# A change to a kernel

A Trainium2 kernel in raw Bass. Each change is traced through the code before it is run; then its result is given, and at the end why.

## The inputs

From the reference program:

~~~python
D_MODEL = 1024
BATCH = 1
SEQ = 1024
DEPTH = 1
DEC_BATCH = 8
DEC_SEQ = 1
PAST_LEN = 2048
PAGE_SIZE = 128
H_A = 8
HD_A = 64
D_A = H_A * HD_A
D_LORA_W = 64
D_LORA_A = 64
D_LORA_G = 128
GN_EPS = 64e-5
H_Q = 8
H_KV = 2
G_Q = H_Q // H_KV
HD_B = 64
D_B = H_Q * HD_B
WINDOW = 128
ATTN_BLOCK = 128
N_KEYS = 128
N_EXPERTS = N_KEYS * N_KEYS
PEER_HEADS = 8
PEER_DKEY = 256
PEER_HALF = PEER_DKEY // 2
PEER_TOPK = 16
PEER_BLOCK = 128
OFF_R = 0
OFF_K = OFF_R + D_A
OFF_V = OFF_K + D_A
OFF_WD = OFF_V + D_A
OFF_AD = OFF_WD + D_LORA_W
OFF_GD = OFF_AD + D_LORA_A
SHIFT_W = OFF_GD + D_LORA_G
OFF_Q = SHIFT_W
OFF_KB = OFF_Q + D_B
OFF_VB = OFF_KB + H_KV * HD_B
OFF_GA = OFF_VB + H_KV * HD_B
OFF_GB = OFF_GA + D_MODEL
D_IN = OFF_GB + D_MODEL
N_MOD = 6
LN_EPS = 1e-5
DEEPNORM_ALPHA = (2.0 * DEPTH) ** 0.25
DEEPNORM_BETA = (8.0 * DEPTH) ** -0.25
NEG_INF = -1e30
kernel_name = 'rwkv7_swa_sink_peer_deepnorm_step'
~~~

The reference program's inputs, by name, type and shape:

~~~text
x_prompt: float32 [1, 1024, 1024]
x_sample: float32 [8, 1, 1024]
state_wkv: float32 [1, 8, 8, 64, 64]
state_shift: float32 [1, 8, 1792]
cache_k_win: float32 [1, 8, 128, 2, 64]
cache_v_win: float32 [1, 8, 128, 2, 64]
c_prompt: float32 [1, 1024]
c_sample: float32 [8, 1024]
ln_in_g: float32 [1024]
ln_in_b: float32 [1024]
w_ada: float32 [1, 1024, 6144]
b_ada: float32 [1, 6144]
w_in: float32 [1, 1024, 4608]
mu_shift: float32 [1, 1792]
rwkv_w0: float32 [1, 512]
rwkv_w2: float32 [1, 64, 512]
rwkv_a0: float32 [1, 512]
rwkv_a2: float32 [1, 64, 512]
rwkv_g2: float32 [1, 128, 512]
rwkv_k_k: float32 [1, 512]
rwkv_k_a: float32 [1, 512]
rwkv_r_k: float32 [1, 8, 64]
rwkv_gn_g: float32 [1, 512]
rwkv_gn_b: float32 [1, 512]
attn_sinks: float32 [1, 8]
w_pa: float32 [1, 512, 1024]
w_pb: float32 [1, 512, 1024]
w_o: float32 [1, 1024, 1024]
ln1_g: float32 [1, 1024]
ln1_b: float32 [1, 1024]
peer_wq: float32 [1, 1024, 2048]
peer_sub_keys: float32 [1, 2, 128, 128]
peer_u: float32 [1, 16384, 1024]
peer_v: float32 [1, 16384, 1024]
ln2_g: float32 [1, 1024]
ln2_b: float32 [1, 1024]
~~~

## The kernel

This version passes the check below. Parts that the changes do not touch are left out, as marked.

~~~python
from contextlib import ExitStack
import concourse.bass as bass
from concourse import mybir
F32 = mybir.dt.float32
F32R = mybir.dt.float32r
BF16 = mybir.dt.bfloat16
U32 = mybir.dt.uint32
ALU = mybir.AluOpType
ACT = mybir.ActivationFunctionType
AX_X = mybir.AxisListType.X
P = 128
D = 1024
KD = D // P
TP = 1024
NS = 8
T = TP + NS
NT = 3
TN = T // NT
HD = 64
NP = 4
NMOD = 48
# ... lines 22 to 24 left out
ALPHA = 2.0 ** 0.25
LN_EPS = 1e-5
GN_EPS = 64e-5
WIN = 128
NB = TP // WIN
NEG = -1e30
NH = 8
TOPK = 16
NKEY = 128
# ... lines 34 to 37 left out
    at = 0
# ... lines 39 to 47 left out
NVEC = _layout(VEC, [("ln_in_g", 8), ("ln_in_b", 8), ("ln_1_g", 8), ("ln_1_b", 8), ("ln_2_g", 8), ("ln_2_b", 8),
                     ("b_ada", NMOD), ("mu", 14), ("w0", 4), ("a0", 4), ("k_k", 4), ("k_a", 4), ("r_k", 4),
                     ("gn_g", 4), ("gn_b", 4)])
SH_M, SC_M, GT_M, SH_F, SC_F, GT_F = (8 * i for i in range(6))
# ... lines 52 to 66 left out
def kernel_program(nc, io):
    with ExitStack() as top:
        def sb(stack, name, shape, dt=F32):
            return stack.enter_context(nc.sbuf_tensor(name, shape, dt))
        def pb(stack, name, shape, dt=F32):
            return stack.enter_context(nc.psum_tensor(name, shape, dt))
        def sm(stack, *names):
            sems = [nc.alloc_semaphore(n) for n in names]
# ... lines 75 to 79 left out
        def sems(stack, *names):
            out = [nc.alloc_semaphore(n) for n in names]
            nc.all_engine_barrier()
            stack.callback(nc.clear_and_free_semaphores, out)
            return out
        consts = sb(top, "consts", [P, NCONST])
        vecs = sb(top, "vecs", [P, NVEC])
        mod = sb(top, "mod", [P, NMOD, 1 + NS])
        env = dict(nc=nc, io=io, sb=sb, pb=pb, sm=sm, sems=sems, consts=consts, vecs=vecs, mod=mod)
# ... lines 89 to 113 left out
        del env["x"], env["h"]
        with ExitStack() as pr:
            for n in ("dh", "dl"):
                env[n] = sb(pr, n, [P, KD, TDN], F32R)
            peer_queries(**env)
            env["sparse"] = Sparse(nc, io, sb, pb, sems, pr, consts)
# ... lines 120 to 128 stand in the diff
def vec(vecs, name, k=None):
    at, n = VEC[name]
    return vecs[:, at:at + n] if k is None else vecs[:, at + k:at + k + 1]
ADA = 256
ADA_FIRST = 8
ADA_REST = NMOD // 2 - ADA_FIRST
class Ada:
    def __init__(self, nc, sb, pb, sems, ph, consts, vecs, mod, c, slab, slots, first, count, tag):
        self.nc, self.consts, self.vecs, self.mod, self.c = nc, consts, vecs, mod, c
# ... lines 138 to 142 left out
        self.cleared, self.summed, self.row_ready, self.turned, self.biased = sems(
            ph, *(f"{n}_{tag}" for n in ("row_cleared", "slab_summed", "ada_row_ready", "ada_row_turned", "ada_biased")))
    def load(self, sp, io, n):
        if n >= self.slots:
            sp.wait_ge(self.summed, n - self.slots + 1)
        sp.dma_start(self.slab[:, n % self.slots], io["w_ada"][n + self.first]).then_inc(self.loaded[n % self.slots], 16)
# ... lines 149 to 163 left out
    def turn(self, pe, n):
# ... lines 165 to 169 left out
    def rows(self, act, n):
# ... lines 171 to 174 left out
    def bias(self, dve, scale_at):
        V = self.nc.vector
        at, size = 2 * self.first, 2 * self.count
# ... lines 178 to 185 left out
def modulation_and_input(nc, io, sb, pb, sm, sems, consts, vecs, mod, x, h, c, **_):
    with ExitStack() as ph:
# ... lines 188 to 192 left out
        x_loaded = (x0, x1, x2)
# ... lines 194 to 208 left out
                    sp.dma_start(io["x_saved"][:, :, t * TN:(t + 1) * TN], norm.tile(t)).then_inc(x_stored, 16)
# ... lines 210 to 234 left out
            def _(dve):
                ada.clear(dve)
                dve.wait_ge(sig_ready, 1)
                nc.vector.tensor_tensor(c[:], c[:], c_sig[:], ALU.mult).then_inc(silu_ready, 1)
                dve.wait_ge(small_loaded, 32)
                norm.centre(dve)
                link = Chain(dve, norm.chain)
                norm.scale_tile(dve, link, 0)
                norm.scale_tile(dve, link, 1)
                ada.bias(dve, SC_M)
                norm.scale_tile(dve, link, 2)
                dve.wait_ge(ada.biased, 2)
                norm.modulate_samples(dve, mod, h, SC_M, SH_M)
# ... lines 248 to 268 left out
class Norm:
    def __init__(self, nc, sb, pb, sm, ph, consts, vecs, x, name):
        self.nc, self.consts, self.vecs, self.x, self.name = nc, consts, vecs, x, name
        self.mean = sb(ph, f"mean_{name}", [P, NT, TN])
        self.rstd = sb(ph, f"rstd_{name}", [P, NT, TN])
        self.square = sb(ph, f"square_{name}", [P, NT, KD, TN])
# ... lines 275 to 282 left out
    def sums(self, out, src):
        for k in range(KD):
            mm = self.nc.tensor.matmul(out[:, 0:TN], col(self.consts, "mean"), src[:, k], start=k == 0, stop=k == KD - 1)
        return mm
    def sum_mean(self, pe, t):
        if t >= 2:
            pe.wait_ge(self.mean_ready, t)
        self.sums(self.mean_ps[t % 2], self.tile(t)).then_inc(self.mean_summed, 1)
# ... lines 291 to 301 left out
    def root(self, act, t):
        act.wait_ge(self.var_summed, t + 2)
        self.nc.scalar.activation(self.rstd[:, t], self.var_ps[t % 2][:, 0:TN], ACT.Sqrt,
                                  bias=col(self.consts, "ln_eps")).then_inc(self.std_ready, 1)
# ... lines 306 to 310 left out
    def scale_tile(self, dve, link, t):
        V = self.nc.vector
# ... lines 313 to 315 left out
        for k in range(KD):
            xk = self.tile(t)[:, k]
            V.tensor_scalar(xk, xk, vec(self.vecs, f"ln_{self.name}_g", k), vec(self.vecs, f"ln_{self.name}_b", k),
                            ALU.mult, ALU.add).then_inc(self.scaled, 1)
    def modulate_prompt(self, act, mod, h, sc, sh):
        for t in range(NT):
            tok = slice(t * TN, min((t + 1) * TN, TP))
            act.wait_ge(self.scaled, (t + 1) * KD + 1)
            for k in range(KD):
                self.nc.scalar.activation(h[:, k, tok], self.x[:, k, tok], ACT.Identity, scale=mod[:, sc + k, 0:1],
                                          bias=mod[:, sh + k, 0:1]).then_inc(self.modulated, 1)
    def modulate_samples(self, dve, mod, h, sc, sh):
        link = Chain(dve, self.modulated_samples)
        V = self.nc.vector
# ... lines 330 to 332 left out
def layernorm(nc, io, sb, pb, sm, consts, vecs, mod, x, name, h=None, modulate=None, out=None, **_):
    with ExitStack() as ph:
        norm = Norm(nc, sb, pb, sm, ph, consts, vecs, x, name)
        stored, = sm(ph, f"stored_{name}")
        with nc.Block() as block:
            @block.tensor
            def _(pe):
                for t in range(NT):
                    norm.sum_mean(pe, t)
                for t in range(NT):
                    norm.sum_square(pe, t)
            @block.scalar
            def _(act):
                for t in range(NT):
                    norm.copy(act, t)
                for t in range(NT):
                    norm.square_tile(act, t)
                for t in range(NT):
                    norm.root(act, t)
                if modulate:
                    norm.modulate_prompt(act, mod, h, *modulate)
            @block.vector
            def _(dve):
                norm.centre(dve)
                link = Chain(dve, norm.chain)
                for t in range(NT):
                    norm.scale_tile(dve, link, t)
                if modulate:
                    norm.modulate_samples(dve, mod, h, *modulate)
            @block.sync
            def _(sp):
                for t in range(NT):
                    tok = slice(t * TN, (t + 1) * TN)
                    sp.wait_ge(norm.scaled, (t + 1) * KD + 1)
                    sp.dma_start((io["x_saved"] if out is None else out)[:, :, tok], norm.tile(t)).then_inc(stored, 16)
                    if modulate:
                        sp.wait_ge(norm.modulated, (t + 1) * KD + 1)
                        if t == NT - 1:
                            sp.wait_ge(norm.modulated_samples, 3)
                        sp.dma_start(io["h_saved"][:, :, tok], h[:, :, tok]).then_inc(stored, 16)
                sp.wait_ge(stored, NT * (32 if modulate else 16) + 1)
def rwkv_inputs(nc, io, sb, pb, sems, consts, vecs, x, h, ya, ob, kt, kh, bh, vt, sgd, pc, ws, **_):
# ... lines 375 to 389 left out
    with ExitStack() as ph:
        w = sb(ph, "w", [P, 3, KD, P])
        w_small = sb(ph, "w_small", [P, NP, P])
        before = sb(ph, "before", [P, 14, NS])
# ... lines 394 to 410 left out
        with nc.Block() as block:
            @block.sync
            def _(sp):
                def load(n):
                    if n >= 3:
                        sp.wait_ge(projected, n - 2)
                    sp.dma_start(w[:, n % 3], io["w_in"][n]).then_inc(w_loaded[n % 3], 16)
# ... lines 418 to 506 left out
            def _(pool):
                for q in range(3):
                    for s in range(2):
                        nc.gpsimd.memset(raw[s][q][:, 0:1], 0.0).then_inc(edges_ready, 1)
# ... lines 511 to 570 left out
        self.nc, self.io, self.h, self.first = nc, io, h, first
# ... lines 572 to 574 left out
        self.loaded, self.summed, self.taken, self.stored = sm(
            ph, *(f"side_{n}_{tag}" for n in ("loaded", "summed", "taken", "stored")))
    def load(self, sp, n):
        sp.wait_ge(self.summed, n * NT + 1)
        sp.dma_start(self.w[:], self.io["w_side"][bass.ds(n + self.first, 1)].rearrange("o p k n -> p (o k) n"))\
            .then_inc(self.loaded, 16)
# ... lines 581 to 593 left out
        for at in products:
# ... lines 595 to 608 left out
def rwkv_scan(nc, io, sb, pb, sm, consts, x, h, ya, kt, kh, bh, vt, pc, **_):
    NL = len(LEVELS)
    with ExitStack() as ph:
        room = x[:].rearrange("p k n -> p (k n)")
        at = [0]
# ... lines 614 to 852 left out
            def _(sp):
                side.transfer(sp, NC)
                sp.wait_ge(state_ready, NC + 2)
                sp.dma_start(io["wkv_prompt_out"], state).then_inc(saved, 16)
                sp.wait_ge(saved, 17)
# ... lines 858 to 861 left out
        state, part, part2 = (room[:, q * n_state:(q + 1) * n_state].rearrange("p (a b c) -> p a b c", a=NP, b=NS)
                              for q in range(3))
        sum_ps = pb(ph, "sum_ps", [P, NP, NS, HD])
        spread_ps = pb(ph, "spread_ps", [P, NP, NS, HD])
        loaded, part_ready, summed, used, state_ready, chain, stored = sm(
            ph, "state_loaded", "part_ready", "part_summed", "sums_used", "new_state", "samples_chain", "new_state_stored")
# ... lines 868 to 872 left out
            def _(sp):
                sp.dma_start(state, io["state_wkv"]).then_inc(loaded, 16)
                sp.wait_ge(state_ready, 2)
                sp.dma_start(io["wkv_sample_out"], state).then_inc(stored, 16)
                sp.wait_ge(stored, 17)
            @block.tensor
            def _(pe):
                for n, (src, out) in enumerate(((part, sum_ps), (part2, spread_ps), (part, sum_ps))):
                    pe.wait_ge(part_ready, n + 2)
                    for p in range(NP):
                        mm = nc.tensor.matmul(out[:, p].rearrange("p a b -> p (a b)"), col(consts, "headsum"),
                                              src[:, p].rearrange("p a b -> p (a b)"), start=True, stop=True)
                    mm.then_inc(summed, 1)
# ... lines 886 to 906 left out
        square, rstd = ([sb(ph, f"gn_{what}{q}", [P, NT, TN]) for q in range(2)] for what in ("square", "rstd"))
# ... lines 908 to 918 left out
            def _(sp):
                sp.dma_start(g2[:], io["g2"]).then_inc(g2_loaded, 16)
                for n in range(ADA_REST):
                    ada.load(sp, io, n)
# ... lines 923 to 1005 left out
            bias = sb(ph, "bias", [P, 2, NH * 2 * WIN])
# ... lines 1007 to 1028 left out
                def _(sp):
                    sp.dma_start(qkv[:, NP:], io["side_saved"][:, NP:6]).then_inc(kv_loaded, 16)
                    sp.dma_start(qkv[:, 0:NP], io["side_saved"][:, 0:NP]).then_inc(q_loaded, 16)
                    sp.dma_start(bias[:], io["att_bias"]).then_inc(loaded, 16)
                    sp.dma_start(sinks[:], io["sinks"]).then_inc(loaded, 16)
                    sp.wait_ge(kv_loaded, 17)
                    sp.dma_start(io["k_win_prompt_out"], qkv[:, 4, TP - WIN:TP]).then_inc(kv_stored, 16)
                    sp.dma_start(io["v_win_prompt_out"], qkv[:, 5, TP - WIN:TP]).then_inc(kv_stored, 16)
                    side.transfer(sp, LEFT)
                    sp.wait_ge(kv_stored, 33)
# ... lines 1039 to 1069 left out
                            mm = nc.tensor.transpose(pt_ps[:, b, 0], vt[:, (4 * r + b) * P:(4 * r + b + 1) * P], col(consts, "ident"))
# ... lines 1071 to 1108 left out
                            mm = nc.tensor.transpose(ot_ps[:, c], o[:, c].rearrange("p a b -> p (a b)"), col(consts, "ident"))
# ... lines 1110 to 1222 left out
                    nc.tensor.transpose(v_ps[:], vt[:, TP:T], col(consts, "ident")).then_inc(pe_step, 1)
                    pe.wait_ge(dve_step, 5)
                    pe.wait_ge(act_step, 2)
                    nc.tensor.transpose(s_ps[:, 0:WIN], s_t[:].rearrange(flat), col(consts, "ident"))
# ... lines 1227 to 1229 left out
                    nc.tensor.transpose(pt_ps[:], s[:, 0:WIN], col(consts, "ident")[0:64, 0:64]).then_inc(pe_step, 1)
                    nc.tensor.transpose(row_ps[:], s[:, WIN:], col(consts, "ident")[0:64, 0:64]).then_inc(pe_step, 1)
# ... lines 1232 to 1287 left out
        gate = sb(ph, "gate", [P, 2, 2, T])
        part = sb(ph, "merge_part", [P, 2, 2, TN])
# ... lines 1290 to 1295 left out
        w_loaded, g_loaded = (w0_loaded, w1_loaded), (g0_loaded, g1_loaded)
# ... lines 1297 to 1299 left out
            def _(sp):
                with sp.Fori(0, KD // TURN) as i:
                    for m in range(TURN):
                        s = m % 2
                        sp.wait_ge(w_free, i * TURN + m + 2)
                        sp.dma_start(w[:, s].rearrange("p q k n -> p (q k n)"), io["w_merge"][bass.ds(i * TURN + m, 1)].rearrange("o p k n -> p (o k n)"))\
                            .then_inc(w_loaded[s], 16)
                        sp.dma_start(gate[:, s], io["side_saved"][:, bass.ds(i * (2 * TURN) + (2 * m + 6), 2), :])\
                            .then_inc(g_loaded[s], 16)
                sp.dma_start(x[:], io["x_saved"]).then_inc(x_back, 16)
                sp.wait_ge(x_back, 17)
# ... lines 1311 to 1325 left out
            def _(act):
                with act.Fori(0, KD // TURN) as i:
                    for m in range(TURN):
                        act.wait_ge(g_loaded[m % 2], i * (TURN * 8) + (m // 2 * 16 + 17))
                        nc.scalar.activation(gate[:, m % 2], gate[:, m % 2], ACT.Sigmoid).then_inc(gates_ready, 1)
                        for n in range(m * NT, (m + 1) * NT):
                            act.wait_ge(used, i * (TURN * NT) + (n + SETS + 2))
                            nc.scalar.activation(mh[:, bass.ds(i * TURN + m, 1), n % NT * TN:(n % NT + 1) * TN],
                                                 whole[:, n % 2].unsqueeze(1), ACT.Copy).then_inc(high, 1)
# ... lines 1335 to 1367 left out
        (u0, u1, self.high_ready, self.split, self.summed, self.ready, s0, s1) = sm(
            ph, *(f"{n}_{tag}" for n in ("w0_loaded", "w1_loaded", "w_high_ready", "w_split", "product_summed",
                                         "product_ready", "product0_stored", "product1_stored")))
        self.loaded, self.stored = (u0, u1), (s0, s1)
    def load(self, sp, n, slot):
        sp.wait_ge(self.split, n + 2)
        sp.dma_start(self.raw[:, slot], self.w[bass.ds(n + self.first, 1)].rearrange("o p k n -> p (o k) n"))\
            .then_inc(self.loaded[slot], 16)
# ... lines 1376 to 1408 left out
            def _(sp):
                for s in range(2):
                    mixed.load(sp, s, s)
                with sp.Fori(0, KD // 2 - 1) as i:
                    for s in range(2):
                        mixed.load(sp, i * 2 + (s + 2), s)
            @block.gpsimd
            def _(pool):
                pool.sem_inc(mixed.split, 2)
                with pool.Fori(0, KD // 2) as i:
                    for s in range(2):
                        mixed.split_low(pool, i * 2 + s, s)
            @block.tensor
            def _(pe):
                pe.sem_inc(mixed.summed, 2)
                with pe.Fori(0, KD // 2) as i:
                    for s in range(2):
                        for t in range(NT):
                            mixed.multiply(pe, i * 2 + s, s, t)
            @block.scalar
            def _(act):
                with act.Fori(0, KD // 2) as i:
                    for s in range(2):
                        mixed.split_high(act, i * 2 + s, s, i)
# ... lines 1433 to 1450 left out
TSP = 512
TDN = TP - TSP
TS = TSP + NS
SAMPLES = TSP // P
# ... lines 1455 to 1473 left out
        rows = sb(ph, "rows", [P, 2, KD, P])
# ... lines 1475 to 1482 left out
        HALF = KD // 2
        def members(i):
            return (i * P, P) if i < SAMPLES else (TSP, NS)
# ... lines 1486 to 1488 left out
                def load(n):
                    if n >= 2:
                        sp.wait_ge(w_low, n - 1)
                    sp.dma_start(raw[:, n % 2], io["peer_wq"][n]).then_inc(w_loaded[n % 2], 16)
# ... lines 1493 to 1539 left out
            def _(pool):
                for n in range(COUNT):
                    pool.wait_ge(w_high, n + 1)
                    if n >= 2:
                        pool.wait_ge(summed, n - 1)
                    nc.gpsimd.tensor_tensor(wl[:, n % 2], raw[:, n % 2], wh[:, n % 2].bitcast(F32), ALU.subtract)\
                        .then_inc(w_low, 1)
# ... lines 1547 to 1593 left out
RU, RV = 4, 8
GRP = 4
NSTEP = 4
U_SAMPLES = TSP
V_SAMPLES = TSP
class Sparse:
    def __init__(self, nc, io, sb, pb, sems, ph, consts):
        self.nc, self.io, self.consts = nc, io, consts
# ... lines 1602 to 1604 left out
        self.gate = sb(ph, "pick_gate", [P, SAMPLES, P])
# ... lines 1606 to 1615 left out
        self.ff = sb(ph, "ff_out", [P, 2, 512])
        self.ff_ps = pb(ph, "ff_ps", [P, 2, 512])
# ... lines 1618 to 1624 left out
        V = self.nc.vector
# ... lines 1626 to 1668 left out
        V = self.nc.vector
# ... lines 1670 to 1704 left out
        self.nc.tensor.transpose(ps, self.weight[:], col(self.consts, "ident")).then_inc(self.w_turned, 1)
# ... lines 1706 to 1730 left out
        for half in range(2):
# ... lines 1732 to 1750 left out
        self.m, self.sparse, self.i = m, sparse, i
        self.samples = sparse and i == SAMPLES
        self.at = i * P if sparse else TS + i * P
        self.n = NS if self.samples else P
SELECT = [Kind(m, k == "S", i) for m, (k, i) in enumerate(
    [("S", 0), ("S", 1), ("S", 2), ("D", 0), ("S", 3), ("D", 1), ("D", 2), ("S", 4), ("D", 3)])]
NSEL = len(SELECT)
NQ = 2 * NH
# ... lines 1759 to 1775 left out
        self.picked, self.turned, self.weighted = {}, {}, {}
        self.stage = {}
        self.rows_at = {0: 0.0}
        self.now = 0.0
        self.step = 0
# ... lines 1781 to 1819 left out
    def weights(self, now, out, turn=True):
        for i, (what, at) in list(self.stage.items()):
# ... lines 1822 to 1844 left out
    def done(self):
        return self.gv * GRP >= self.total_v
# ... lines 1847 to 1851 left out
    for kind in SELECT:
        m = kind.m
        for step in range(STEPS):
# ... lines 1855 to 1866 left out
    now = pe = 0.0
    piece = 0
# ... lines 1869 to 1928 left out
    feed.now = now
    return out
def peer_up(nc, io, sb, pb, sems, consts, dh, dl, sparse, feed, **_):
    order = plan_up(feed)
    fills = {}
# ... lines 1934 to 1936 left out
    with ExitStack() as ph:
# ... lines 1938 to 1957 left out
        top = sb(ph, "top", [P, NH, TOPK])
# ... lines 1959 to 1963 left out
        slot = sb(ph, "slot", [P, 3, NH, TOPK])
# ... lines 1965 to 1980 left out
        with nc.Block(no_gpsimd_drain=True) as block:
# ... lines 1982 to 2019 left out
            def _(pool):
                for e in order:
                    if e[0] == "gather_u":
                        sparse.gather_u(pool, e[1])
                    elif e[0] == "gather_v":
                        sparse.gather_v(pool, e[1])
            @block.tensor
            def _(pe):
                ident = col(consts, "ident")
# ... lines 2029 to 2032 left out
                for e in order:
# ... lines 2034 to 2044 left out
                    elif e[0] == "scores":
                        _, m, half = e
# ... lines 2047 to 2083 left out
            def _(act):
                S = nc.scalar
                for e in order:
# ... lines 2087 to 2098 left out
                    elif e[0] == "scores":
                        _, m, half = e
# ... lines 2101 to 2132 left out
            def _(dve):
                link = Link(dve, chain)
                V = nc.vector
                def select(kind):
# ... lines 2137 to 2168 left out
                    for a0, a1, nb, at in ((0, AFIRST, TOPK, 0), (AFIRST, TOPK, AFIRST, EARLY)):
                        part = [n, NH, a1 - a0, nb]
# ... lines 2171 to 2250 left out
                for e in order:
# ... lines 2252 to 2260 left out
                    elif e[0] == "gates":
                        g = e[1]
                        d = g // NGRP
                        if g % NGRP == 0:
                            turn = next(k.m for k in SELECT if not k.sparse and k.i == d)
# ... lines 2266 to 2288 left out
                        sparse.weigh(dve, e[1])
GR = 2
PAIRS = NKEY // GR
GLOAD = 8
GWAIT = 2
# ... lines 2294 to 2308 stand in the diff
            now += feed.groups(now, out) * 0.5
            cost = feed.dots(now, out)
            if not cost:
                return
            now += cost * 0.5
    for p in range(PAIRS):
        for q, block in enumerate(BLOCKS):
# ... lines 2316 to 2320 left out
            if p + 1 < PAIRS and q in (2, 5):
                c = (p + 1) * GR + q // 4
                out += [("low_v", c), ("low_w", c)]
                if c + 2 < NKEY:
                    out.append(("load_v", c + 2))
            out.append(("piece", p, q, block))
            if q in (1, 4):
                out.append(("add", p, BLOCKS[q - 1]))
# ... lines 2329 to 2343 stand in the diff
        vh = dh[:].rearrange("p (s r k) n -> p s r (k n)", s=2, r=GR)
        vl = dl[:].rearrange("p (s r k) n -> p s r (k n)", s=2, r=GR)
        hid = sb(ph, "hidden_back", [P, 2, TDN])
        g = sb(ph, "g_back", [P, 2, TDN // (GS), GLOAD, GS])
# ... lines 2348 to 2365 stand in the diff
                        if c == 0:
                            sp.dma_start(g[:, 0], io["gates"][:, :, 0:GLOAD]).then_inc(g_loaded[0], 16)
                        if cut >= 0 and s < NKEY // GLOAD:
                            if s >= 2:
                                sp.wait_ge(weighted, (s - 1) * GLOAD)
                            b = slice(cut * (TDN // GS) // GCUTS, (cut + 1) * (TDN // GS) // GCUTS)
                            sp.dma_start(g[:, s % 2, b], io["gates"][:, b, s * GLOAD:(s + 1) * GLOAD])\
                                .then_inc(g_loaded[s % 2], 16)
                        if c >= 2:
                            sp.wait_ge(weighted, c - 1)
                        sp.dma_start(hid[:, c % 2], io["hidden_saved"][c]).then_inc(h_loaded[c % 2], 16)
                        if c >= 2:
                            sp.wait_ge(v_low, c - 1)
                        sp.dma_start(v_raw[:, c % 2], io["v"][c * NKEY:(c + 1) * NKEY]).then_inc(v_loaded[c % 2], 16)
                    elif e[0] == "rows":
# ... lines 2381 to 2391 stand in the diff
                    if e[0] == "gather_u":
                        sparse.gather_u(pool, e[1])
                    elif e[0] == "gather_v":
                        sparse.gather_v(pool, e[1])
            @block.scalar
            def _(act):
                S = nc.scalar
                for e in order:
                    if e[0] == "split_v":
# ... lines 2401 to 2405 left out
                        S.activation(vh[:, s, r], v_raw[:, c % 2], ACT.Copy).then_inc(v_high, 1)
                    elif e[0] == "weigh_v":
                        c = e[1]
                        s, r = c // GR % 2, c % GR
                        act.wait_ge(weighted, c + 1)
                        if c // GR >= 2:
                            act.wait_ge(kept, c // GR - 1)
                        S.activation(wh[:, s, r], prod[:, c % 2], ACT.Copy).then_inc(w_high, 1)
                    elif e[0] == "gelu":
                        sparse.gelu(act, e[1])
                    elif e[0] == "turn_weights":
# ... lines 2417 to 2425 stand in the diff
                    if e[0] == "piece":
                        _, p, q, m = e
                        if q == 0:
                            pe.wait_ge(v_low, GR * (p + 1))
                            pe.wait_ge(w_low, GR * (p + 1))
                        whole = m >= KEPT
                        if whole and fills[e[:3]]:
                            pe.wait_ge(taken, fills[e[:3]])
                        ps = turn_ps if whole else kept_ps[m]
                        for r in range(GR):
                            for v, w in ((vh, wh), (vh, wl), (vl, wh)):
                                start = r == 0 and v is vh and w is wh
                                stop = r == GR - 1 and v is vl
                                mm = nc.tensor.matmul(ps[:], v[:, p % 2, r, m * P:(m + 1) * P], w[:, p % 2, r],
                                                      start=start and (whole or p == 0),
                                                      stop=stop and (whole or p == PAIRS - 1))
                        if whole:
# ... lines 2443 to 2448 stand in the diff
                        sparse.turn(pe, e[1], turn_ps[:, 0:P])
                    elif e[0] == "combine":
                        sparse.combine(pe, e[1])
# ... lines 2452 to 2460 stand in the diff
                        dve.wait_ge(h_loaded[c % 2], 16 * (c // 2 + 1))
                        if c % GLOAD == 0:
                            s = c // GLOAD
                            dve.wait_ge(g_loaded[s % 2], 16 * GCUTS * (s // 2) + (16 if s % 2 == 0 else 16 * GCUTS))
                        if c >= 2:
                            dve.wait_ge(w_low, c - 1)
                        V.tensor_tensor(prod[:, c % 2].rearrange("p (b t) -> p b t", t=GS),
                                        hid[:, c % 2].rearrange("p (b t) -> p b t", t=GS),
                                        g[:, c // GLOAD % 2, :, c % GLOAD], ALU.mult).then_inc(weighted, 1)
                    elif e[0] == "low_v":
# ... lines 2471 to 2475 left out
                        V.tensor_tensor(vl[:, s, r], v_raw[:, c % 2], vh[:, s, r].bitcast(F32), ALU.subtract)\
                            .then_inc(v_low, 1)
                    elif e[0] == "low_w":
                        c = e[1]
                        s, r = c // GR % 2, c % GR
                        dve.wait_ge(w_high, c + 1)
                        V.tensor_tensor(wl[:, s, r], prod[:, c % 2], wh[:, s, r].bitcast(F32), ALU.subtract)\
                            .then_inc(w_low, 1)
                    elif e[0] == "add":
                        _, p, m = e
# ... lines 2486 to 2567 stand in the diff
    def put(name, a):
        at, n = CONST[name]
        t[:, at:at + n] = a
    i64 = np.eye(HD)
    blocks = np.kron(np.eye(2), np.ones((HD, HD)))
# ... lines 2573 to 2591 left out
def _host_inputs(v):
# ... lines 2593 to 2606 left out
    vecs = np.zeros((P, NVEC), np.float32)
    for name, src in (("ln_in_g", "ln_in_g"), ("ln_in_b", "ln_in_b"), ("ln_1_g", "ln1_g"), ("ln_1_b", "ln1_b"),
                      ("ln_2_g", "ln2_g"), ("ln_2_b", "ln2_b"), ("b_ada", "b_ada"), ("mu", "mu_shift"),
                      ("w0", "rwkv_w0"), ("a0", "rwkv_a0"), ("k_k", "rwkv_k_k"), ("k_a", "rwkv_k_a"),
                      ("r_k", "rwkv_r_k"), ("gn_g", "rwkv_gn_g"), ("gn_b", "rwkv_gn_b")):
        at, n = VEC[name]
# ... lines 2613 to 2657 left out
def kernel(**inputs):
# ... lines 2659 to 2662 left out
    arrays = _host_inputs(inputs)
    io = {n: nc.dram_tensor("in_" + n, a.shape, mybir.dt.from_np(a.dtype), kind="ExternalInput").ap()
          for n, a in arrays.items()}
    io["x_saved"] = nc.dram_tensor("x_saved", [P, KD, T], F32, kind="Internal").ap()
    io["side_saved"] = nc.dram_tensor("side_saved", [P, SIDE, T], F32, kind="Internal").ap()
# ... lines 2668 to 2674 stand in the diff
    io["hidden_saved"] = nc.dram_tensor("hidden_saved", [NKEY, P, TDN], F32, kind="Internal").ap()
    for n, shape in _OUTS.items():
        io[n] = nc.dram_tensor("out_" + n, shape, F32, kind="ExternalOutput").ap()
    kernel_program(nc, io)
    r = run_bass_kernel_spmd(nc, [{"in_" + n: a for n, a in arrays.items()}], core_ids=[0]).results[0]
    def rows(a):
# ... lines 2681 to 2690 left out
~~~

## The check

Each version is built for the chip and then run in the instruction-level simulator with its race detector on. The run must end, and the outputs must be finite and agree with the reference within bounds. A version can fail by a data race, a semaphore race, a deadlock, NaN or inf, wrong values, a read of memory that it has not written, or a refusal by the build. The simulator fills memory that was never written with NaN and refuses most reads of bytes that still belong to an earlier tile.

## Change 1, to the kernel above

~~~diff
--- before.py
+++ after.py
@@ -120,9 +120,6 @@
             env["feed"] = Feed(UP_INTERVAL)
             peer_up(**env)
             peer_down(**env)
-        env["x"] = sb(top, "x_back", [P, KD, T])
-        peer_output(**env)
-        layernorm(**env, name="2", out=io["y_out"])
 def col(consts, name):
     at, n = CONST[name]
     return consts[:, at:at + n]
@@ -2294,15 +2291,40 @@
 GCUTS = GLOAD - GWAIT
 KEPT = 5
 BLOCKS = (5, 0, 1, 6, 2, 3, 7, 4)
+TL = 256
+ENDS = (("s", 0, TL, 0), ("s", TL, TL, TL), ("s", TSP, NS, TP), ("d", 0, TL, TSP), ("d", TL, TL, TSP + TL))
+SPARSE_ENDS = 3
+ON_DVE = 5
 def plan_down(feed):
     out = []
     POSITION = 1.5
     now, feed.interval = feed.now, DOWN_INTERVAL
+    later = []
+    folded = 0
     out += [("load_v", 0), ("load_v", 1)]
     for c in range(GR):
         out += [("split_v", c), ("weigh_v", c), ("low_v", c), ("low_w", c), ("load_v", c + 2)]
+    def ends(turn):
+        nonlocal folded
+        while folded <= SAMPLES and feed.step >= (folded * NSTEP + NSTEP if folded < SAMPLES else SAMPLES * NSTEP + 1):
+            later.append((now + 6.0, ("back", folded)))
+            later.append((now + 13.0, ("fold", folded, 0)))
+            later.append((now + 15.0, ("fold", folded, 1)))
+            folded += 1
+            if folded > SAMPLES:
+                later.append((now + 16.0, ("load_dense",)))
+                at = now + 18.0
+                for group in ((0, 1), (2,)):
+                    for stage in range(5):
+                        for t in group:
+                            later.append((at, ("end", t, stage)))
+                            at += 2.5
+                later.append((at, ("alpha",)))
+        while later and later[0][0] <= now and (turn or later[0][1][0] != "fold"):
+            out.append(later.pop(0)[1])
     def sparse_work(turn):
         nonlocal now
+        ends(turn)
         while True:
             feed.issue(now, out)
             feed.weights(now, out, turn)
@@ -2329,15 +2351,18 @@
             now += POSITION
             sparse_work(q in (1, 2, 4, 5))
     out.append(("add", PAIRS - 1, BLOCKS[6]))
-    while not feed.done():
+    while not feed.done() or later or folded <= SAMPLES:
         now += 1.0
         sparse_work(True)
+    out += [("join", m) for m in BLOCKS]
+    for stage in range(5):
+        out += [("end", t, stage) for t in (3, 4)]
     return out
-def peer_down(nc, io, sb, pb, sems, consts, dh, dl, sparse, feed, **_):
+def peer_down(nc, io, sb, pb, sems, consts, vecs, mod, dh, dl, sparse, feed, **_):
     order = plan_down(feed)
     fills = {}
     for e in order:
-        if e[0] == "turn_weights" or (e[0] == "piece" and e[3] >= KEPT):
+        if e[0] in ("turn_weights", "fold") or (e[0] == "piece" and e[3] >= KEPT):
             fills[e[:3]] = len(fills)
     with ExitStack() as ph:
         v_raw = sb(ph, "v_raw", [P, 2, D])
@@ -2348,18 +2373,40 @@
         prod = sb(ph, "weighted_hidden", [P, 2, TDN])
         wh = sb(ph, "w_high", [P, 2, GR, TDN], F32R)
         wl = sb(ph, "w_low", [P, 2, GR, TDN], F32R)
-        acc = sb(ph, "acc", [P, KD, TDN])
+        acc = sb(ph, "acc", [P, KD - KEPT, TDN])
+        xs = sb(ph, "x_sparse", [P, KD, TS])
+        rows = sb(ph, "ff_back", [P, 2, KD, P])
+        part = sb(ph, "ff_part", [P, KD // 2, P])
+        rstd = sb(ph, "rstd_2", [P, 2, TL])
+        xd = sparse.v[:, 0:RV // 2].rearrange("p r d -> p (r d)").rearrange("p (k n) -> p k n", k=KD)
+        square = sparse.v[:, RV // 2:].rearrange("p r d -> p (r d)").rearrange("p (s k n) -> p s k n", s=2, k=KD)
+        HALF = KD // 2
         kept_ps = [pb(ph, f"kept_ps{m}", [P, TDN]) for m in range(KEPT)]
         turn_ps = pb(ph, "turn_ps", [P, TDN])
-        (v0, v1, h0, h1, g0, g1, v_high, v_low, weighted, w_high, w_low, summed, taken, cleared, kept, kept_taken,
-         stored) = sems(
+        (v0, v1, h0, h1, g0, g1, v_high, v_low, weighted, w_high, w_low, summed, taken, cleared, kept, last_summed,
+         xs_loaded, xd_loaded, r0, r1, ff_turned, ff_scaled, ff_added, dense_scaled, joined, ln_mean, ln_centred, ln_squared, ln_var,
+         ln_root, ln_inverted, ln_multiplied, ln_scaled, ln_scaled_act, y_stored) = sems(
             ph, "v0_loaded", "v1_loaded", "h0_loaded", "h1_loaded", "g0_loaded", "g1_loaded", "v_high", "v_low", "weighted",
-            "w_high", "w_low", "turn_summed", "turn_taken", "acc_cleared", "pair_summed", "kept_taken", "acc_stored")
-        v_loaded, h_loaded, g_loaded = (v0, v1), (h0, h1), (g0, g1)
+            "w_high", "w_low", "turn_summed", "turn_taken", "acc_cleared", "pair_summed", "last_summed",
+            "xs_loaded", "xd_loaded", "rows0_loaded", "rows1_loaded", "ff_turned", "ff_scaled", "ff_added", "dense_scaled", "joined",
+            "ln_mean", "ln_centred", "ln_squared", "ln_var", "ln_root", "ln_inverted", "ln_multiplied", "ln_scaled", "ln_scaled_act",
+            "y_stored")
+        v_loaded, h_loaded, g_loaded, r_loaded = (v0, v1), (h0, h1), (g0, g1), (r0, r1)
+        def members(i):
+            return (i * P, P) if i < SAMPLES else (TSP, NS)
+        def end_tile(t):
+            which, at, n, _ = ENDS[t]
+            return (xs if which == "s" else xd)[:, :, at:at + n]
+        def end_ps(t, half):
+            n = ENDS[t][2]
+            return sparse.ff_ps[:, t % 2, half * TL:half * TL + n]
         with nc.Block(no_gpsimd_drain=True) as block:
             @block.sync
             def _(sp):
                 for e in order:
+                    if e == ("load_v", 2):
+                        sp.dma_start(xs[:, :, 0:TSP], io["x_saved"][:, :, 0:TSP]).then_inc(xs_loaded, 16)
+                        sp.dma_start(xs[:, :, TSP:TS], io["x_saved"][:, :, TP:T]).then_inc(xs_loaded, 16)
                     if e[0] == "load_v":
                         c = e[1]
                         s, cut = c // GLOAD + 1, c % GLOAD - GWAIT
@@ -2381,11 +2428,25 @@
                         sparse.load_rows(sp, e[1])
                     elif e[0] == "take":
                         sparse.store(sp, e[1])
-                sp.wait_ge(kept_taken, KEPT)
-                sp.wait_ge(cleared, 3 + 3 * PAIRS)
-                sp.dma_start(io["acc_saved"], acc[:]).then_inc(stored, 16)
-                sp.wait_ge(stored, 16)
+                    elif e[0] == "back":
+                        i = e[1]
+                        at, n = members(i)
+                        sp.wait_ge(sparse.ff_stored, 64 * (NSTEP * (i + 1) if i < SAMPLES else NSTEP * SAMPLES + 1))
+                        if i >= 2:
+                            sp.wait_ge(ff_turned, 2 * (i - 1))
+                        sp.dma_start(rows[0:n, i % 2], io["ff_rows"][at:at + n].rearrange("p (k n) -> p k n", k=KD))\
+                            .then_inc(r_loaded[i % 2], 16)
+                    elif e[0] == "load_dense":
+                        sp.wait_ge(sparse.v_used, (V_SAMPLES + NS) // GRP)
+                        sp.dma_start(xd, io["x_saved"][:, :, TSP:TP]).then_inc(xd_loaded, 16)
+                    elif e[0] == "end" and e[2] == 4:
+                        t = e[1]
+                        _, _, n, at = ENDS[t]
+                        sp.wait_ge(ln_scaled, ON_DVE * (t + 1))
+                        sp.wait_ge(ln_scaled_act, (KD - ON_DVE) * (t + 1))
+                        sp.dma_start(io["y_out"][:, :, at:at + n], end_tile(t)).then_inc(y_stored, 16)
                 sp.wait_ge(sparse.ff_stored, 64 * (SAMPLES * NSTEP + 1))
+                sp.wait_ge(y_stored, 16 * len(ENDS))
             @block.gpsimd
             def _(pool):
                 for e in order:
@@ -2417,9 +2478,30 @@
                         sparse.spread(act, e[1], turn_ps[:, 0:P], taken)
                     elif e[0] == "take":
                         sparse.take(act, e[1])
-                act.wait_ge(kept, PAIRS)
-                for m in range(KEPT):
-                    S.activation(acc[:, m], kept_ps[m][:], ACT.Copy).then_inc(kept_taken, 1)
+                    elif e[0] == "alpha":
+                        act.wait_ge(xd_loaded, 16)
+                        for m in BLOCKS:
+                            S.activation(xd[:, m], xd[:, m], ACT.Copy, scale=ALPHA).then_inc(dense_scaled, 1)
+                    elif e[0] == "end" and e[2] == 2:
+                        t = e[1]
+                        act.wait_ge(ln_centred, t + 1)
+                        act.wait_ge(sparse.v_used, (V_SAMPLES + NS) // GRP)
+                        if t >= 2:
+                            act.wait_ge(ln_var, t - 1)
+                        S.activation(square[:, t % 2, :, 0:ENDS[t][2]], end_tile(t), ACT.Square).then_inc(ln_squared, 1)
+                    elif e[0] == "end" and e[2] == 3:
+                        t = e[1]
+                        act.wait_ge(ln_var, t + 1)
+                        if t >= 2:
+                            act.wait_ge(ln_multiplied, t - 1)
+                        S.activation(rstd[:, t % 2, 0:ENDS[t][2]], end_ps(t, 1), ACT.Sqrt, bias=col(consts, "ln_eps")).then_inc(ln_root, 1)
+                    elif e[0] == "end" and e[2] == 4:
+                        t = e[1]
+                        act.wait_ge(ln_multiplied, t + 1)
+                        for k in range(ON_DVE, KD):
+                            xk = end_tile(t)[:, k]
+                            S.activation(xk, xk, ACT.Identity, scale=vec(vecs, "ln_2_g", k), bias=vec(vecs, "ln_2_b", k))\
+                                .then_inc(ln_scaled_act, 1)
             @block.tensor
             def _(pe):
                 for e in order:
@@ -2443,6 +2525,35 @@
                             mm.then_inc(summed, 1)
                         elif q == len(BLOCKS) - 1:
                             mm.then_inc(kept, 1)
+                        elif p == PAIRS - 1:
+                            mm.then_inc(last_summed, 1)
+                    elif e[0] == "fold":
+                        _, i, f = e
+                        n = members(i)[1]
+                        if fills[e[:3]]:
+                            pe.wait_ge(taken, fills[e[:3]])
+                        pe.wait_ge(r_loaded[i % 2], 16 * (i // 2 + 1))
+                        for k in range(HALF):
+                            mm = nc.tensor.transpose(turn_ps[:, k * P:k * P + n], rows[0:n, i % 2, f * HALF + k],
+                                                     col(consts, "ident")[0:n, 0:n])
+                        mm.then_inc(ff_turned, 1)
+                    elif e[0] == "end" and e[2] in (0, 3):
+                        t = e[1]
+                        if e[2] == 0:
+                            pe.wait_ge(sparse.ff_taken, SAMPLES * NSTEP + 1)
+                            if t < SPARSE_ENDS:
+                                pe.wait_ge(ff_added, 2 * (SAMPLES + 1))
+                            else:
+                                pe.wait_ge(joined, KD)
+                            if t >= 2:
+                                pe.wait_ge(ln_root, t - 1)
+                            src, half, done = end_tile(t), 0, ln_mean
+                        else:
+                            pe.wait_ge(ln_squared, t + 1)
+                            src, half, done = square[:, t % 2, :, 0:ENDS[t][2]], 1, ln_var
+                        for k in range(KD):
+                            mm = nc.tensor.matmul(end_ps(t, half), col(consts, "mean"), src[:, k], start=k == 0, stop=k == KD - 1)
+                        mm.then_inc(done, 1)
                     elif e[0] == "turn_weights":
                         if fills[e[:3]]:
                             pe.wait_ge(taken, fills[e[:3]])
@@ -2452,9 +2563,9 @@
             @block.vector
             def _(dve):
                 V = nc.vector
-                for m in range(KEPT, KD):
+                for m in range(KD - KEPT):
                     V.memset(acc[:, m], 0.0).then_inc(cleared, 1)
-                sums = 0
+                sums = kept_joined = 0
                 for e in order:
                     if e[0] == "weigh_v":
                         c = e[1]
@@ -2486,82 +2597,62 @@
                         sums += 1
                         dve.wait_ge(summed, sums)
                         dve.wait_ge(cleared, 3 + max(0, sums - 3))
-                        V.tensor_tensor(acc[:, m], acc[:, m], turn_ps[:], ALU.add).then_inc(cleared, 1)
+                        V.tensor_tensor(acc[:, m - KEPT], acc[:, m - KEPT], turn_ps[:], ALU.add).then_inc(cleared, 1)
                         dve.wait_ge(cleared, 3 + sums)
                         dve.sem_inc(taken, 1)
                     elif e[0] == "dot":
                         sparse.dot(dve, e[1])
                     elif e[0] == "weigh":
                         sparse.weigh(dve, e[1])
-def peer_output(nc, io, sb, pb, sems, consts, mod, x, **_):
-    with ExitStack() as ph:
-        acc = sb(ph, "acc_back", [P, KD, TDN])
-        ff = sb(ph, "ff_sparse", [P, KD, TS])
-        rows = sb(ph, "ff_back", [P, 2, KD, P])
-        turn_ps = [pb(ph, f"ff_turn_ps{s}", [P, 4, P]) for s in range(4)]
-        x_loaded, acc_loaded, r0, r1, turned, scaled, weighed, added = sems(
-            ph, "peer_x_loaded", "acc_loaded", "rows0_loaded", "rows1_loaded", "ff_turned", "ff_scaled", "acc_weighed", "ff_added")
-        r_loaded = (r0, r1)
-        HALF = KD // 2
-        def members(i):
-            return (i * P, P) if i < SAMPLES else (TSP, NS)
-        with nc.Block() as block:
-            @block.sync
-            def _(sp):
-                def load(i):
-                    at, n = members(i)
-                    if i >= 2:
-                        sp.wait_ge(turned, 2 * (i - 1))
-                    sp.dma_start(rows[0:n, i % 2], io["ff_rows"][at:at + n].rearrange("p (k n) -> p k n", k=KD))\
-                        .then_inc(r_loaded[i % 2], 16)
-                load(0)
-                load(1)
-                sp.dma_start(acc[:], io["acc_saved"]).then_inc(acc_loaded, 16)
-                sp.dma_start(x[:], io["x_saved"]).then_inc(x_loaded, 16)
-                for i in range(2, SAMPLES + 1):
-                    load(i)
-            @block.tensor
-            def _(pe):
-                for i in range(SAMPLES + 1):
-                    at, n = members(i)
-                    pe.wait_ge(r_loaded[i % 2], 16 * (i // 2 + 1))
-                    for f in range(2):
-                        slot = (2 * i + f) % 4
-                        if 2 * i + f >= 4:
-                            pe.wait_ge(scaled, 2 * i + f - 3)
-                        for k in range(HALF):
-                            mm = nc.tensor.transpose(turn_ps[slot][:, k, 0:n], rows[0:n, i % 2, f * HALF + k],
-                                                     col(consts, "ident")[0:n, 0:n])
-                        mm.then_inc(turned, 1)
-            @block.scalar
-            def _(act):
-                S = nc.scalar
-                act.wait_ge(acc_loaded, 16)
-                for k in range(KD):
-                    S.activation(acc[:, k], acc[:, k], ACT.Identity, scale=mod[:, GT_F + k, 0:1]).then_inc(weighed, 1)
-            @block.vector
-            def _(dve):
-                V = nc.vector
-                for i in range(SAMPLES + 1):
-                    at, n = members(i)
-                    for f in range(2):
+                    elif e[0] == "fold":
+                        _, i, f = e
+                        at, n = members(i)
                         k = slice(f * HALF, (f + 1) * HALF)
-                        g = slice(GT_F + f * HALF, GT_F + (f + 1) * HALF)
-                        gate = mod[:, g, 0:1].to_broadcast([P, HALF, n]) if i < SAMPLES else mod[:, g, 1:]
-                        dve.wait_ge(turned, 2 * i + f + 1)
-                        V.tensor_tensor(ff[:, k, at:at + n], turn_ps[(2 * i + f) % 4][:, :, 0:n], gate, ALU.mult)\
-                            .then_inc(scaled, 1)
-                dve.wait_ge(x_loaded, 16)
-                dve.wait_ge(scaled, 2 * (SAMPLES + 1))
-                for k in range(KD):
-                    V.scalar_tensor_tensor(x[:, k, 0:TSP], x[:, k, 0:TSP], ALPHA, ff[:, k, 0:TSP], ALU.mult, ALU.add)\
-                        .then_inc(added, 1)
-                V.scalar_tensor_tensor(x[:, :, TP:T], x[:, :, TP:T], ALPHA, ff[:, :, TSP:TS], ALU.mult, ALU.add)\
-                    .then_inc(added, 1)
-                for k in range(KD):
-                    dve.wait_ge(weighed, k + 1)
-                    V.scalar_tensor_tensor(x[:, k, TSP:TP], x[:, k, TSP:TP], ALPHA, acc[:, k], ALU.mult, ALU.add)\
-                        .then_inc(added, 1)
+                        g_at = slice(GT_F + f * HALF, GT_F + (f + 1) * HALF)
+                        gate = mod[:, g_at, 0:1].to_broadcast([P, HALF, n]) if i < SAMPLES else mod[:, g_at, 1:]
+                        dve.wait_ge(ff_turned, 2 * i + f + 1)
+                        if 2 * i + f:
+                            dve.wait_ge(ff_added, 2 * i + f)
+                        V.tensor_tensor(part[:, :, 0:n], turn_ps[:].rearrange("p (k n) -> p k n", k=HALF)[:, :, 0:n], gate, ALU.mult)\
+                            .then_inc(ff_scaled, 1)
+                        dve.wait_ge(ff_scaled, 2 * i + f + 1)
+                        dve.sem_inc(taken, 1)
+                        dve.wait_ge(xs_loaded, 32)
+                        V.scalar_tensor_tensor(xs[:, k, at:at + n], xs[:, k, at:at + n], ALPHA, part[:, :, 0:n], ALU.mult, ALU.add)\
+                            .then_inc(ff_added, 1)
+                    elif e[0] == "join":
+                        m = e[1]
+                        if m >= KEPT:
+                            src = acc[:, m - KEPT]
+                        else:
+                            src = kept_ps[m][:]
+                            kept_joined += 1
+                            if kept_joined < KEPT:
+                                dve.wait_ge(last_summed, kept_joined)
+                            else:
+                                dve.wait_ge(kept, PAIRS)
+                        dve.wait_ge(dense_scaled, KD)
+                        V.scalar_tensor_tensor(xd[:, m], src, mod[:, GT_F + m, 0:1], xd[:, m], ALU.mult, ALU.add).then_inc(joined, 1)
+                    elif e[0] == "end" and e[2] == 1:
+                        t = e[1]
+                        n = ENDS[t][2]
+                        dve.wait_ge(ln_mean, t + 1)
+                        V.tensor_tensor(end_tile(t), end_tile(t), end_ps(t, 0).unsqueeze(1).to_broadcast([P, KD, n]), ALU.subtract)\
+                            .then_inc(ln_centred, 1)
+                    elif e[0] == "end" and e[2] == 4:
+                        t = e[1]
+                        n = ENDS[t][2]
+                        r = rstd[:, t % 2, 0:n]
+                        dve.wait_ge(ln_root, t + 1)
+                        V.reciprocal(r, r).then_inc(ln_inverted, 1)
+                        dve.wait_ge(ln_inverted, t + 1)
+                        V.tensor_tensor(end_tile(t), end_tile(t), r.unsqueeze(1).to_broadcast([P, KD, n]), ALU.mult)\
+                            .then_inc(ln_multiplied, 1)
+                        dve.wait_ge(ln_multiplied, t + 1)
+                        for k in range(ON_DVE):
+                            xk = end_tile(t)[:, k]
+                            V.tensor_scalar(xk, xk, vec(vecs, "ln_2_g", k), vec(vecs, "ln_2_b", k), ALU.mult, ALU.add)\
+                                .then_inc(ln_scaled, 1)
 def _consts():
     import numpy as np
     t = np.zeros((P, NCONST), np.float32)
@@ -2668,7 +2759,6 @@
     io["h_saved"] = nc.dram_tensor("h_saved", [P, KD, T], F32, kind="Internal").ap()
     io["h_rows"] = nc.dram_tensor("h_rows", [TS, D], F32, kind="Internal").ap()
     io["ff_rows"] = nc.dram_tensor("ff_rows", [TS, D], F32, kind="Internal").ap()
-    io["acc_saved"] = nc.dram_tensor("acc_saved", [P, KD, TDN], F32, kind="Internal").ap()
     io["gates"] = nc.dram_tensor("gates_saved", [P, TDN * NKEY + GPAD], F32, kind="Internal").ap()[:, 0:TDN * NKEY]\
         .rearrange("p (b k t) -> p b k t", b=TDN // GS, t=GS)
     io["query_saved"] = nc.dram_tensor("query_saved", [2 * NH, P, T], F32, kind="Internal").ap()
~~~

### Trace

1. The hunks in order.
- `kernel_program`: drops `x_back`, `peer_output` and the last `layernorm`.
- `plan_down`: adds `TL`, `ENDS`, `SPARSE_ENDS`, `ON_DVE` and the entries back, fold, load_dense, end, alpha, join.
- `peer_down` head: fold enters `fills`; `acc` shrinks to 3 blocks; new `xs`, `rows`, `part`, `rstd`; `xd` and `square` are views of `sparse.v`; 19 more semaphores; `end_ps` views `sparse.ff_ps`.
- SP: loads `xs`, `rows`, `xd`; stores `y_out`; drops waits on `kept_taken`, `cleared`, `stored`.
- ACT: alpha, Square, Sqrt, Identity for k 5..7; drops the `kept_ps` copies.
- PE: `last_summed`, fold transposes into `turn_ps`, mean and variance matmuls.
- DVE: `acc` index shift, fold, join, centre, scale.
- Host: `acc_saved` removed.

2. Space. Per partition, `acc` falls from 16384 to 6144 bytes. `xs` adds 8·520·4 = 16640, `rows` 8192, `part` 2048, `rstd` 2048. Net growth is 18688 bytes. The other tensors of `Sparse` are left out, so the total cannot be formed. PSUM stays at 5 + 1 + 2 = 8 banks. `xd` takes 4·1024 = 8·512 elements and `square` 2·8·256; the declaration of `sparse.v` is left out.

3. Does the plan keep its order? `folded` runs 0..3 at steps 4, 8, 12, 16, and 4 at step 17. `later` pops only from the front, so back(i), fold(i,0), fold(i,1) stay in order. A fold is popped only when `turn` holds. With `turn` at q = 1 or 4 the add has already been appended; at q = 2 or 5 no whole piece is pending. At q = 6 (block 7) and q = 7 the add is pending and `turn` is false; lines 2329 on are partly left out. The final loop starts after the last add. Folds therefore never sit between a whole piece and its add.

4. `turn_ps` in a fold. PE waits `taken >= fills[e[:3]]`, and keys such as ("fold", 0, 1) are distinct. DVE waits `ff_turned`, reads the bank, waits `ff_scaled >= 2i+f+1`, then does `sem_inc(taken, 1)`. Each fill yields one increment. Four transposes of 128 columns fill the 512 columns exactly; for i = 4 each writes 8 columns at k·128 and DVE reads `[:, :, 0:n]`, the same ones. The DVE operation has one PSUM input.

5. `rows` and `part`. back(2) waits `ff_turned >= 2`, both folds of i = 0; back(4) waits 6, the folds of i = 2, the last user of slot 0. PE waits `r_loaded` at 16, 16, 32, 32, 48, with one DMA in flight per slot. `ff_stored` values are 256, 512, 768, 1024, 1088; the store lines are left out, so whether a later store can fill an earlier count is not visible. `part` is rewritten behind `ff_added >= 2i+f`. `xs_loaded >= 32` covers both loads.

6. `xd` and `square` over `sparse.v`. The load waits `v_used >= 520 // 4 = 130`, and Square waits the same. Alpha waits `xd_loaded`; join waits `dense_scaled >= 8`. Square for t ≥ 2 waits `ln_var >= t-1`, the matmul that read that slot. These close.

7. Can the end stages deadlock? Order for tiles (0,1): stage 0 means on PE, stage 1 centres on DVE, stage 2 squares on ACT, stage 3 variance on PE then Sqrt, stage 4 scale. Every wait names an earlier entry or an earlier step of the same entry. Tile 2 stage 0 waits `ln_root >= 1`, tile 3 waits 2, tile 4 waits 3, all earlier. SP stage 4 waits 5(t+1) and 3(t+1); totals 25 and 15 are reached, and `y_stored` reaches 80.

8. Banks of `ff_ps`. Tile t uses bank t % 2, mean in columns 0..255, variance in 256..511. The variance matmul of t waits `ln_squared`, which followed `ln_centred`, so the DVE read of the mean is over. The mean of t+2 waits `ln_root >= t+1`, so Sqrt has left the bank. The first use waits `ff_taken >= 17`. A `start=True` in the variance half clears bits, not data, and the mean group is finished by then. No two engines meet in a bank.

9. `kept_ps` in join. In the last pair q = 1, 2, 4, 5 (blocks 0, 1, 2, 3) raise `last_summed` to 1..4, and q = 7 (block 4) raises `kept` to 64. Join visits the kept blocks as 0, 1, 2, 3, 4 and waits 1, 2, 3, 4, then `kept >= 64`. The counts match.

10. `acc` in join. The join for m ≥ 5 has no wait on `cleared`. Each add ends with `dve.wait_ge(cleared, 3 + sums)` on the same queue, so the last add has completed (195) before join 5 issues. The value is gate·acc + ALPHA·x, as in the removed code.

11. `rstd` slot reuse. Sqrt for t ≥ 2 waits `ln_multiplied >= t-1`, the last read of the slot by tile t−2. `reciprocal` waits `ln_root`, and the multiply waits `ln_inverted`. The centre write precedes the multiply through `ln_centred`, Square, variance, `ln_root`. Square's read of the tile ends before the multiply by the same chain. DVE scales k 0..4 and ACT k 5..7, both behind `ln_multiplied`, on disjoint bytes.

12. Are neighbours on one engine unordered? The eight alpha operations touch different `xd[:, m]`, and so do the joins. Centre of tile 3 follows `joined >= 8` through `ln_mean`; centre of tile 0 follows `ff_added >= 10` the same way. Centre of tile 4 follows centre of tile 3 on other columns. Each semaphore has one incrementing engine except `taken`, whose increments are chained by the fills.

13. Tokens. `xs` columns 0..511 go to `y_out` 0..511, columns 512..519 to 1024..1031, `xd` to 512..1023. All 1032 are covered, matching the loads from `x_saved`. `x_saved` is written by the earlier `layernorm`, whose SP waits on `stored`. Slices of `xs` and `xd` as matmul moving operands are unit-step runs of 256 or 8.

14. Removed waits. `kept_taken`, `cleared` and `stored` guarded only the removed `acc` store. ACT's `kept >= PAIRS` passes to DVE in join. The kernel now ends with a block built with `no_gpsimd_drain=True`; the last gather is consumed through `v_used`, and SP holds until `y_stored` is 80.

15. Weighing. No printed line shows a fault. The riskiest new access is the DMA into `xd`, which overwrites the gather buffer; `sp.wait_ge(sparse.v_used, (V_SAMPLES + NS) // GRP)` closes it if that semaphore counts combined groups. The open risks are the 18688 extra bytes of SBUF, the semaphore count, the dtype of `sparse.v` as a matmul operand, and the `ff_stored` counts, all decided in lines left out. The forecast is a pass, with a build refusal the next most likely outcome.

Verdict before the run: it passes the check (chance of passing: 57 in 100).

### Result

The version passed the check. It also gave the right result on a Trainium2 chip.

## Why change 1 passed

A near version failed with a data race:

~~~text
PsumBankConflict: PSUM bank conflict (core 0): Activation READ(ff_ps) and the earlier PE WRITE(ff_ps) both use PSUM bank 1, partitions 0-31, and nothing orders them: the earlier instruction is PE instruction #15076 and engine Activation is only synchronized with PE instructions through #15060.
Prior Instruction I-28626 :  PE Matmult out=[dt.float32@ff_ps_set+768:[[1024, 128], [1, 256]]] in=[dt.float32@v_rows_set+6912:[[8192, 128], [1, 256]], dt.float32@consts_set+320:[[1308, 128], [1, 128]]] start_tensor_calc=False stop_tensor_calc=False tile_size=(128, 128) tile_position=(0, 0) 
[cut]
~~~

From that version to this one:

~~~diff
--- before.py
+++ after.py
@@ -2398,7 +2398,7 @@
             which, at, n, _ = ENDS[t]
             return (xs if which == "s" else xd)[:, :, at:at + n]
-        def end_ps(t, bank):
+        def end_ps(t, half):
             n = ENDS[t][2]
-            return sparse.ff_ps[:, bank, t % 2 * TL:t % 2 * TL + n]
+            return sparse.ff_ps[:, t % 2, half * TL:half * TL + n]
         with nc.Block(no_gpsimd_drain=True) as block:
             @block.sync
@@ -2547,13 +2547,11 @@
                                 pe.wait_ge(joined, KD)
                             if t >= 2:
-                                pe.wait_ge(ln_centred, t - 1)
-                            src, bank, done = end_tile(t), 0, ln_mean
+                                pe.wait_ge(ln_root, t - 1)
+                            src, half, done = end_tile(t), 0, ln_mean
                         else:
                             pe.wait_ge(ln_squared, t + 1)
-                            if t >= 2:
-                                pe.wait_ge(ln_root, t - 1)
-                            src, bank, done = square[:, t % 2, :, 0:ENDS[t][2]], 1, ln_var
+                            src, half, done = square[:, t % 2, :, 0:ENDS[t][2]], 1, ln_var
                         for k in range(KD):
-                            mm = nc.tensor.matmul(end_ps(t, bank), col(consts, "mean"), src[:, k], start=k == 0, stop=k == KD - 1)
+                            mm = nc.tensor.matmul(end_ps(t, half), col(consts, "mean"), src[:, k], start=k == 0, stop=k == KD - 1)
                         mm.then_inc(done, 1)
                     elif e[0] == "turn_weights":
~~~

The last layernorm moves into `sparse.ff_ps`, two banks shared by PE, DVE and ACT, and this is where the change could most easily break. The Trainium skill, "PSUM — Partial Sum Buffer", states the deciding rule: two engines on one bank and quadrant collide even on disjoint columns, so the guard is by bank.

The near version placed variances at `sparse.ff_ps[:, bank, t % 2 * TL:t % 2 * TL + n]`, all in bank 1. The plan issues the variance of tile 0, then of tile 1, and the latter waits only on `ln_squared`. ACT's Sqrt of tile 0 waits `ln_var >= 1`. The message shows that pair: the PE write at `ff_ps_set+768` is 512 + 256, bank 1 upper half, an odd tile, against a later Activation read of bank 1. Tile 3 does not fit: Sqrt of tile 2 stands before Square of tile 3 in ACT's queue, and Sqrt of tile 3 waits `ln_var >= 4`. The write is the variance of tile 1, and the read is Sqrt of tile 0.

The passing version uses `sparse.ff_ps[:, t % 2, half * TL:half * TL + n]`, one bank per tile parity. Within a tile the chain `ln_mean`, `ln_centred`, `ln_squared`, `ln_var` orders every access. Across tiles, `pe.wait_ge(ln_root, t - 1)` before the mean holds PE until Sqrt of tile t−2 has left the bank. The chip run gave the right result as well.

The trace in hindsight. Step 8 decided it: it set the banks by `t % 2` and closed reuse with the `ln_root` wait. Two details are false. Step 1 counts 19 more semaphores, but the list grows from 17 to 35: 20 names are new, 2 are dropped, and the net is 18. Step 3 calls lines 2329 on partly left out, but the diff prints them; the left-out lines of that loop are 2316 to 2320. Neither detail touches the outcome. Step 15 ranked the `xd` load as riskiest; the near version's run points at the `ff_ps` banks instead.

Steps 2, 3, 5, 6 and 14 rested on left-out lines: the SBUF total, the placing of the add after q = 6, `ff_stored`, `v_used`, and the step counts in `Feed`. The pass settles the space, the semaphore count, the dtype of `sparse.v` (the message prints float32 for `v_rows_set`) and, for the race detector, the `ff_stored` and `v_used` counts.

To carry over. When pipelined tiles share a PSUM tensor between matmuls and ScalarE or VectorE readers, map each slice to its bank and check that every write into a bank waits on the last reader of that bank, even where the columns differ.
